# Holding the expert dot products' row operand in PSUM banks 4 and 5, with the PSUM job rotation cut to four banks from the second half's layer-0 FFN transposes on

A Trainium2 kernel in raw Bass, reviewed for correctness before it was run.

## The reference

~~~python
import jax, jax.numpy as jnp
from jax import lax
import numpy as np
D_MODEL = 1024
BATCH = 1
SEQ = 512
DEPTH = 2
DEC_BATCH = 8
DEC_SEQ = 1
PAST_LEN = 1024
PAGE_SIZE = 128
N_EVEN = (DEPTH + 1) // 2
N_ODD = DEPTH // 2
D_CONV = D_MODEL // 2
CONV_W = 3
N_HEADS_B = 8
HEAD_DIM_B = (D_MODEL // 2) // N_HEADS_B
D_ATT = N_HEADS_B * HEAD_DIM_B
DILATED_PAIRS = ((128, 1), (512, 4), (2048, 16))
WINDOW_MAX = max(w for w, _ in DILATED_PAIRS)
ATT_BLOCK = 128
NEG_INF = -1e30
POOL_WINDOWS = (2, 4, 8, 16)
POOL_GROUP = D_MODEL // len(POOL_WINDOWS)
POOL_STATE = max(POOL_WINDOWS) - 1
PEER_HEADS = 8
PEER_QDIM = 256
PEER_HALF = PEER_QDIM // 2
N_KEYS = 128
N_EXPERTS = N_KEYS * N_KEYS
PEER_TOPK = 16
PEER_CHUNK = 256
NORM_EPS = 1e-6
kernel_name = 'hybrid_conv_dilated_pool_peer_step'
def rms_norm(x, g):
    x32 = x.astype(jnp.float32)
    r = lax.rsqrt(jnp.mean(x32 * x32, axis=-1, keepdims=True) + NORM_EPS)
    return (x32 * r).astype(x.dtype) * g
def split_projection(h, w_in):
    p = h @ w_in
    cuts = [D_CONV, 2 * D_CONV, 3 * D_CONV, 3 * D_CONV + D_ATT, 3 * D_CONV + 2 * D_ATT]
    return jnp.split(p, cuts, axis=-1)
def gated_short_conv(gate_b, u_hist, conv_w):
    T = gate_b.shape[1]
    y = conv_w[0] * u_hist[:, 0:T]
    for i in range(1, CONV_W):
        y = y + conv_w[i] * u_hist[:, i:i + T]
    return gate_b * y
def to_heads(t):
    return t.reshape(t.shape[0], t.shape[1], N_HEADS_B, HEAD_DIM_B)
def dilated_branch_prompt(q, k, v, window, dil):
    b, S, H, hd = q.shape
    n_back = window // dil
    L = S // dil
    nb = -(-L // ATT_BLOCK)
    pad_end = nb * ATT_BLOCK - L
    def residues(t):
        return t.reshape(b, L, dil, H, hd).transpose(0, 2, 1, 3, 4).reshape(b * dil, L, H, hd)
    qb = jnp.pad(residues(q), ((0, 0), (0, pad_end), (0, 0), (0, 0))).reshape(b * dil, nb, ATT_BLOCK, H, hd)
    def band(t):
        tb = jnp.pad(residues(t), ((0, 0), (ATT_BLOCK, pad_end), (0, 0), (0, 0)))
        tb = tb.reshape(b * dil, nb + 1, ATT_BLOCK, H, hd)
        return jnp.concatenate([tb[:, :-1], tb[:, 1:]], axis=2)
    kb, vb = band(k), band(v)
    s = jnp.einsum('bnqhd,bnkhd->bnhqk', qb, kb)
    qi = jnp.arange(ATT_BLOCK)[:, None]
    ki = jnp.arange(2 * ATT_BLOCK)[None, :]
    dist = qi + ATT_BLOCK - ki
    key_pos = (jnp.arange(nb) * ATT_BLOCK - ATT_BLOCK)[:, None, None] + ki[None]
    mask = ((dist >= 0) & (dist <= n_back))[None] & (key_pos >= 0)
    s = jnp.where(mask[None, :, None], s, NEG_INF)
    m = jnp.max(s, axis=-1, keepdims=True)
    p = jnp.exp(s - m)
    den = jnp.sum(p, axis=-1)
    o = jnp.einsum('bnhqk,bnkhd->bnqhd', p, vb) / den.transpose(0, 1, 3, 2)[..., None]
    lse = (m[..., 0] + jnp.log(den)).transpose(0, 1, 3, 2)
    o = o.reshape(b * dil, nb * ATT_BLOCK, H, hd)[:, :L]
    lse = lse.reshape(b * dil, nb * ATT_BLOCK, H)[:, :L]
    o = o.reshape(b, dil, L, H, hd).transpose(0, 2, 1, 3, 4).reshape(b, S, H, hd)
    lse = lse.reshape(b, dil, L, H).transpose(0, 2, 1, 3).reshape(b, S, H)
    return o, lse
def dilated_branch_sample(q, k_all, v_all, window, dil, wb):
    T = q.shape[1]
    n_back = window // dil
    idx = wb + jnp.arange(T)[:, None] - jnp.arange(n_back + 1)[None, :] * dil
    valid = idx >= 0
    idx = jnp.maximum(idx, 0)
    kg = k_all[:, idx]
    vg = v_all[:, idx]
    s = jnp.einsum('bthd,btjhd->bhtj', q, kg)
    s = jnp.where(valid[None, None], s, NEG_INF)
    m = jnp.max(s, axis=-1, keepdims=True)
    p = jnp.exp(s - m)
    den = jnp.sum(p, axis=-1)
    o = jnp.einsum('bhtj,btjhd->bthd', p, vg) / den.transpose(0, 2, 1)[..., None]
    lse = (m[..., 0] + jnp.log(den)).transpose(0, 2, 1)
    return o, lse
def combine_branches(branches):
    o = jnp.stack([br[0] for br in branches])
    lse = jnp.stack([br[1] for br in branches])
    wts = jax.nn.softmax(lse, axis=0)
    return jnp.sum(wts[..., None] * o, axis=0)
def even_mixer_prompt(h, w_in, conv_w, w_out):
    b, S, _ = h.shape
    gate_b, gate_c, xv, q, k, v = split_projection(h, w_in)
    u_hist = jnp.pad(gate_c * xv, ((0, 0), (CONV_W - 1, 0), (0, 0)))
    y_a = gated_short_conv(gate_b, u_hist, conv_w)
    q, k, v = to_heads(q), to_heads(k), to_heads(v)
    qf = q.astype(jnp.float32) * HEAD_DIM_B ** -0.5
    kf, vf = k.astype(jnp.float32), v.astype(jnp.float32)
    y_b = combine_branches([dilated_branch_prompt(qf, kf, vf, w, d) for w, d in DILATED_PAIRS])
    y_b = y_b.reshape(b, S, D_ATT).astype(h.dtype)
    out = jnp.concatenate([y_a, y_b], axis=-1) @ w_out
    wb = min(WINDOW_MAX, S)
    return out, u_hist[:, -(CONV_W - 1):], k[:, S - wb:], v[:, S - wb:]
def even_mixer_sample(h, conv_state, k_state, v_state, w_in, conv_w, w_out):
    b, T, _ = h.shape
    gate_b, gate_c, xv, q, k, v = split_projection(h, w_in)
    u_hist = jnp.concatenate([conv_state.astype(h.dtype), gate_c * xv], axis=1)
    y_a = gated_short_conv(gate_b, u_hist, conv_w)
    q, k, v = to_heads(q), to_heads(k), to_heads(v)
    wb = k_state.shape[1]
    k_all = jnp.concatenate([k_state.astype(h.dtype), k], axis=1)
    v_all = jnp.concatenate([v_state.astype(h.dtype), v], axis=1)
    qf = q.astype(jnp.float32) * HEAD_DIM_B ** -0.5
    kf, vf = k_all.astype(jnp.float32), v_all.astype(jnp.float32)
    y_b = combine_branches([dilated_branch_sample(qf, kf, vf, w, d, wb) for w, d in DILATED_PAIRS])
    y_b = y_b.reshape(b, T, D_ATT).astype(h.dtype)
    out = jnp.concatenate([y_a, y_b], axis=-1) @ w_out
    return out, u_hist[:, -(CONV_W - 1):], k_all[:, -wb:], v_all[:, -wb:]
def pool_mix(u, pool_w, pool_b, pool_scale, n_out):
    b, L, _ = u.shape
    u32 = u.astype(jnp.float32)
    csum = jnp.concatenate([jnp.zeros_like(u32[:, :1]), jnp.cumsum(u32, axis=1)], axis=1)
    rows = jnp.arange(1, L + 1, dtype=jnp.float32)
    groups = []
    for g, w in enumerate(POOL_WINDOWS):
        c = csum[:, :, g * POOL_GROUP:(g + 1) * POOL_GROUP]
        lagged = jnp.pad(c[:, :L + 1 - w], ((0, 0), (w - 1, 0), (0, 0)))
        mean = (c[:, 1:] - lagged) / jnp.minimum(rows, w)[None, :, None]
        groups.append(mean - u32[:, :, g * POOL_GROUP:(g + 1) * POOL_GROUP])
    y = jnp.stack(groups, axis=2)[:, L - n_out:].astype(u.dtype)
    y = jnp.einsum('btgc,gcd->btgd', y, pool_w) + pool_b
    return y.reshape(b, n_out, D_MODEL) * pool_scale
def peer_ffn(h, wq, subkeys, u_tab, v_tab):
    b, T, D = h.shape
    n = b * T
    chunk = min(PEER_CHUNK, n)
    n_chunks = -(-n // chunk)
    hc = jnp.pad(h.reshape(n, D), ((0, n_chunks * chunk - n), (0, 0))).reshape(n_chunks, chunk, D)
    sk = subkeys.astype(jnp.float32)
    def retrieve(hb):
        q = (hb @ wq).astype(jnp.float32).reshape(chunk, PEER_HEADS, 2, PEER_HALF)
        s = jnp.einsum('nhcd,hckd->nhck', q, sk)
        sv, si = lax.top_k(s, PEER_TOPK)
        cand = (sv[:, :, 0, :, None] + sv[:, :, 1, None, :]).reshape(chunk, PEER_HEADS, PEER_TOPK * PEER_TOPK)
        cs, ci = lax.top_k(cand, PEER_TOPK)
        i1 = jnp.take_along_axis(si[:, :, 0], ci // PEER_TOPK, axis=-1)
        i2 = jnp.take_along_axis(si[:, :, 1], ci % PEER_TOPK, axis=-1)
        expert = i1 * N_KEYS + i2
        g = jax.nn.softmax(cs, axis=-1)
        act = jax.nn.gelu(jnp.einsum('nd,nhkd->nhk', hb, u_tab[expert]).astype(jnp.float32), approximate=False)
        return jnp.einsum('nhk,nhkd->nd', (g * act).astype(hb.dtype), v_tab[expert])
    out = lax.map(retrieve, hc)
    return out.reshape(n_chunks * chunk, D)[:n].reshape(b, T, D)
def setup_inputs(seed: int = 0) -> dict:
    key = jax.random.key(seed)
    ks = jax.random.split(key, 20)
    f32 = jnp.float32
    wb = min(WINDOW_MAX, PAST_LEN)
    def nrm(k, shape, scale):
        return jax.random.normal(k, shape, f32) * scale
    return {
        'x_prompt': nrm(ks[0], (BATCH, SEQ, D_MODEL), 1.0),
        'x_sample': nrm(ks[1], (DEC_BATCH, DEC_SEQ, D_MODEL), 1.0),
        'state_conv': nrm(ks[2], (N_EVEN, DEC_BATCH, CONV_W - 1, D_CONV), 1.0),
        'state_win_k': nrm(ks[3], (N_EVEN, DEC_BATCH, wb, N_HEADS_B, HEAD_DIM_B), 1.0),
        'state_win_v': nrm(ks[4], (N_EVEN, DEC_BATCH, wb, N_HEADS_B, HEAD_DIM_B), 1.0),
        'state_pool': nrm(ks[5], (N_ODD, DEC_BATCH, POOL_STATE, D_MODEL), 1.0),
        'norm_mix': 1.0 + nrm(ks[6], (DEPTH, D_MODEL), 0.1),
        'w_in_ab': nrm(ks[7], (N_EVEN, D_MODEL, 3 * D_CONV + 3 * D_ATT), D_MODEL ** -0.5),
        'conv_w': nrm(ks[8], (N_EVEN, CONV_W, D_CONV), 0.5),
        'w_out_ab': nrm(ks[9], (N_EVEN, D_CONV + D_ATT, D_MODEL), (D_CONV + D_ATT) ** -0.5),
        'pool_w': nrm(ks[10], (N_ODD, len(POOL_WINDOWS), POOL_GROUP, POOL_GROUP), POOL_GROUP ** -0.5),
        'pool_b': nrm(ks[11], (N_ODD, len(POOL_WINDOWS), POOL_GROUP), 0.01),
        'pool_scale': 1.0 + nrm(ks[12], (N_ODD, D_MODEL), 0.1),
        'norm_ffn': 1.0 + nrm(ks[13], (DEPTH, D_MODEL), 0.1),
        'peer_wq': nrm(ks[14], (DEPTH, D_MODEL, PEER_HEADS * PEER_QDIM), D_MODEL ** -0.5),
        'peer_subkeys': nrm(ks[15], (DEPTH, PEER_HEADS, 2, N_KEYS, PEER_HALF), PEER_HALF ** -0.5),
        'peer_u': nrm(ks[16], (DEPTH, N_EXPERTS, D_MODEL), D_MODEL ** -0.5),
        'peer_v': nrm(ks[17], (DEPTH, N_EXPERTS, D_MODEL), 0.2),
        'norm_final': 1.0 + nrm(ks[18], (D_MODEL,), 0.1),
    }
def reference(x_prompt, x_sample, state_conv, state_win_k, state_win_v, state_pool,
              norm_mix, w_in_ab, conv_w, w_out_ab, pool_w, pool_b, pool_scale,
              norm_ffn, peer_wq, peer_subkeys, peer_u, peer_v, norm_final):
    xp, xs = x_prompt, x_sample
    conv_p, conv_s, wk_p, wk_s, wv_p, wv_s, pool_p, pool_s = [], [], [], [], [], [], [], []
    for l in range(DEPTH):
        hp = rms_norm(xp, norm_mix[l])
        hs = rms_norm(xs, norm_mix[l])
        if l % 2 == 0:
            e = l // 2
            op, cp, kp, vp = even_mixer_prompt(hp, w_in_ab[e], conv_w[e], w_out_ab[e])
            osm, cs, ksm, vsm = even_mixer_sample(hs, state_conv[e], state_win_k[e], state_win_v[e],
                                                  w_in_ab[e], conv_w[e], w_out_ab[e])
            conv_p.append(cp); conv_s.append(cs)
            wk_p.append(kp); wk_s.append(ksm)
            wv_p.append(vp); wv_s.append(vsm)
        else:
            o = l // 2
            op = pool_mix(hp, pool_w[o], pool_b[o], pool_scale[o], hp.shape[1])
            pool_p.append(hp[:, -POOL_STATE:])
            hcat = jnp.concatenate([state_pool[o].astype(hs.dtype), hs], axis=1)
            osm = pool_mix(hcat, pool_w[o], pool_b[o], pool_scale[o], hs.shape[1])
            pool_s.append(hcat[:, -POOL_STATE:])
        xp = xp + op
        xs = xs + osm
        xp = xp + peer_ffn(rms_norm(xp, norm_ffn[l]), peer_wq[l], peer_subkeys[l], peer_u[l], peer_v[l])
        xs = xs + peer_ffn(rms_norm(xs, norm_ffn[l]), peer_wq[l], peer_subkeys[l], peer_u[l], peer_v[l])
    y_prompt = rms_norm(xp, norm_final)
    y_sample = rms_norm(xs, norm_final)
    return (y_prompt, y_sample, jnp.stack(conv_p), jnp.stack(conv_s), jnp.stack(wk_p), jnp.stack(wk_s),
            jnp.stack(wv_p), jnp.stack(wv_s), jnp.stack(pool_p), jnp.stack(pool_s))
_drawn_inputs = setup_inputs
def setup_inputs(seed=0):
    import zlib
    import numpy as np
    out = dict(_drawn_inputs(seed))
    spreads = {}
    factors = {'pool_b': 6.141}
    for name, (base, spread) in spreads.items():
        noise = np.random.default_rng([zlib.crc32(name.encode()), seed]).standard_normal(out[name].shape)
        drawn = base * np.exp(spread * noise) if base else spread * noise
        out[name] = __import__('jax').numpy.asarray(drawn.astype(out[name].dtype))
    for name, factor in factors.items():
        out[name] = (out[name] * factor).astype(out[name].dtype)
    return out
~~~

## The kernel before

This version passed the check below.

Parts that the change does not touch are left out, as marked.

~~~python
import concourse.bass as bass
from concourse import mybir
from concourse.alu_op_type import AluOpType as ALU
from contextlib import ExitStack
import math
f32 = mybir.dt.float32
u32 = mybir.dt.uint32
i32 = mybir.dt.int32
ACT = mybir.ActivationFunctionType
AX = mybir.AxisListType
P = 128
D = 1024
KD = D // P
SEQ = 512
T = SEQ // P
B = 8
L = 2
NH = 8
HD = 64
DA = NH * HD
CA = DA // P
PAST = 1024
PH = 8
HC = 2 * PH
NK = 128
NE = NK * NK
TOP = 16
EPS = 1e-6
NEG = -1e30
LOWEST = -3.0e38
POOL_W = (2, 4, 8, 16)
NG = len(POOL_W)
GW = D // NG
PS = max(POOL_W) - 1
WC = P
NW = 3
BT = T // 2
BN = BT * P
HT_N = BN + B
NB = 5
ACC_BANK = 6
U_SLOTS = 5
V_SLOTS = 8
DIAGS = 4
SETS = 4
PAIRS = TOP // 2
LOW = PH * B
SAMPLE_ROWS = 65
LOC = (P, P, SAMPLE_ROWS)
TASKS = T * PH + 1
NORMS = ((1, 2, 0), (1, 2, 0), (3, 4), (3, 4), (1, 2), (1, 2), (3, 4, 0), (3, 4, 0), (1,), (2,), (3,), (4,), (0,))
FINAL = 8
def has_sample(l, b):
    return (l, b) in ((0, 0), (1, 1))
def pieces(l, b):
    out = []
    e = 4 * l + 2 * b
    def norm(e):
        out.extend([(("squares", e), 2), (("normed", e), 2)])
    def transposed(e):
        for j in range(BT):
            for half in range(2):
                out.append((("hT", e, j, half), 1))
        if has_sample(l, b):
            out.append((("hT", e, "s", 0), 1))
    norm(e)
    if (l, b) == (0, 0):
        transposed(e)
        out.append((("small",), 1))
# ... lines 70 to 152 left out
EARLY = 4
def opening():
    todo = pieces(0, 0)
    n = [piece for piece, _ in todo].index(("sc", 0, 0, EARLY - 1)) + 1
    return [piece for piece, _ in todo[:n]], todo[n:]
AHEAD = TOP // 2
HALF = TOP // 2
def searched_at(task):
    return (task - 1) * TOP - AHEAD
def agenda():
    found = {}
    def spread(todo, start, end):
        scale = (end - start) / sum(n for _, n in todo)
        at = float(start)
        for piece, n in todo:
            found.setdefault(math.floor(at), []).append(piece)
            at += n * scale
    spread(opening()[1], -TOP, 1.5 * TOP)
    for l, b, start, queries, end in ((0, 1, 1.5 * TOP, 12 * TOP, 19 * TOP), (1, 0, 19 * TOP, 27 * TOP, TASKS * TOP),
                                      (1, 1, TASKS * TOP, 43 * TOP, 50 * TOP)):
        todo = pieces(l, b)
        n = [piece for piece, _ in todo].index(("q", l, b, 0))
        spread(todo[:n], start, queries)
        spread(todo[n:], queries, end)
    for at, todo in found.items():
        for piece in todo:
            if piece[0] == "sc":
                l, b, hc = piece[1:]
                assert at + TOP + 1 < searched_at(l * TASKS + b * BT * PH + hc // 2), piece
    return found
AGENDA = agenda()
# ... lines 184 to 190 left out
CLOSING = closing()
def is_sample(tau):
    return tau % TASKS == T * PH
def steps(tau):
    return PAIRS if is_sample(tau) else TOP
def first(tau):
    return tau * TOP - tau // TASKS * (TOP - PAIRS)
def places(tau, k):
    n = TOP // steps(tau)
    return range(k * n, (k + 1) * n)
def jobs_of(piece):
    kind = piece[0]
    if kind in ("hT", "p", "v", "kn", "wo", "wt", "skT", "pp", "pps", "pl", "q", "sc"):
        return [piece]
    if kind == "small":
        return [("conv_state",), ("conv_w",)]
    if kind == "own":
        return [("kns",), ("qns",)]
    if kind == "tails":
        return [("us",)] if piece[1] == 0 else [("utail",)]
    if kind == "attend":
        b, m = piece[1:]
        out = []
        if m + 1 < BT * NH:
            out.append(("s", b, m + 1))
        if 0 <= m < BT * NH:
            out.append(("pT", b, m))
        if m >= 1 and (m - 1) % NH == NH - 1:
            out.append(("yT", b, (m - 1) // NH))
        return out
    if kind in ("qrep", "so"):
        return [piece]
    if kind == "weights":
        return [("ssT",), ("spT",)]
    return []
def all_pieces():
    return [piece for l in range(L) for b in range(2) for piece, _ in pieces(l, b)]
def chunk_list():
    return [piece for piece in all_pieces() if piece[0] in ("p", "v", "wo", "q")]
def psum_jobs():
    names = [job for piece in all_pieces() for job in jobs_of(piece)]
    return {name: (i % NB, i // NB) for i, name in enumerate(names)}
def build(nc, x_prompt, x_sample, state_conv, state_win_k, state_win_v, state_pool, norm_mix, w_in_ab,
          conv_w, w_out_ab, pool_w, pool_b, pool_scale, norm_ffn, peer_wq, peer_subkeys, peer_u, peer_v,
          norm_final, y_prompt, y_sample, conv_prompt, conv_sample, win_k_prompt, win_k_sample,
          win_v_prompt, win_v_sample, pool_prompt, pool_sample):
    JOBS = psum_jobs()
    ctx = ExitStack()
    with ctx:
        def sb(name, shape, dt=f32):
            return ctx.enter_context(nc.sbuf_tensor(name, shape, dt))
        def sem(name):
            return ctx.enter_context(nc.semaphore(name))
        X = sb("X", [P, T + 1, D])
        H = sb("H", [P, (T + 1) * D])
        Hv = H[:, :].rearrange("p (s d) -> p s d", d=D)
        HT = sb("HT", [P, KD, HT_N])
        SC = sb("SC", [P, T * HC * NK + 2 * NK])
        RING = sb("RING", [P, (U_SLOTS + V_SLOTS) * D])
        WCH = sb("WCH", [P, NW, KD, WC])
        KT = sb("KT", [P, CA, SEQ])
        VN = sb("VN", [P, T, DA])
        YT = sb("YT", [P, KD, HT_N])
        SKT = sb("SKT", [P, HC, NK])
        G = sb("G", [P, D])
        hrep = sb("hrep", [P, D])
        ident = sb("ident", [P, P])
        COUNT = sb("COUNT", [P, T, P])
        MASKED = sb("MASKED", [P, T, P])
        POOL_CUR = sb("POOL_CUR", [P, NG, P])
        POOL_PREV = sb("POOL_PREV", [P, NG, P])
        POOL_FIRST = sb("POOL_FIRST", [P, NG, P])
        POOL_STATE_M = sb("POOL_STATE_M", [P, NG, B])
        POOL_NEW_M = sb("POOL_NEW_M", [P, NG, B])
# ... lines 265 to 279 left out
        W = sb("W", [P, 4 * 2 * NK])
# ... lines 281 to 299 left out
        gate = sb("gate", [P, SETS, TOP])
        u_rows = RING[:, 0:U_SLOTS * D].rearrange("p (s d) -> p s d", d=D)
        v_rows = RING[:, U_SLOTS * D:].rearrange("p (s d) -> p s d", d=D)
        KV = 3 * DA
        kv = RING[:, 0:2 * KV].rearrange("p (a t n) -> p a t n", a=2, t=3)
# ... lines 305 to 318 left out
        UW = BN + 2
# ... lines 320 to 324 left out
        Y = SC[:, o:o + 2 * DA].rearrange("p (a n) -> p a n", a=2)
        S = H[:, 3 * D:4 * D].rearrange("p (a n) -> p a n", a=2)
        PT = H[:, 4 * D:5 * D].rearrange("p (a n) -> p a n", a=2)
        utail = S[:, 0, :]
        YTf = YT[:, :, :].rearrange("p k n -> p (k n)")
        qp = YTf[:, 0:2 * HT_N].rearrange("p (a n) -> p a n", a=2)
        sc_s = YTf[:, 2 * HT_N:2 * HT_N + 4 * NK].rearrange("p (a c k) -> p a c k", a=2, c=2)
        pT = [SC[:, b * BT * HC * NK:b * BT * HC * NK + BT * D].rearrange("p (t c n) -> p t c n", t=BT, c=KD)
              for b in range(2)]
        prev_rows = YTf[:, 2 * HT_N + 4 * NK:2 * HT_N + 4 * NK + D]
        poolw = KT[:, :, :].rearrange("p c n -> p (c n)").rearrange("p (g k n) -> p g k n", g=NG, k=2)
        pscale = VN[:, 0:2, :].rearrange("p a n -> p (a n)")
        pbias = VN[:, 2:4, :].rearrange("p a n -> p (a n)")
        HTf = HT[:, :, :].rearrange("p k n -> p (k n)")
        sk_nat1 = HTf[:, 0:HC * P].rearrange("p (h d) -> p h d", h=HC)
        pstate = HTf[:, 0:D]
        SCt = SC[:, 0:T * HC * NK].rearrange("p (t h k) -> p t h k", t=T, h=HC)
        sc64 = SC[:, T * HC * NK:T * HC * NK + 2 * NK]
        sel = W[:, :].rearrange("p (b n) -> p b n", b=B)
        dist = COUNT[:, :, :].bitcast(i32)
        tplus1 = cand[:, 0:P]
        window = cand[:, P:2 * P]
        POOL_STEPS = 8 + 5 * NG
        o += 2 * DA
        S_all = SC[:, o:o + 3 * B * NH].rearrange("p (t b h) -> p t b h", t=3, b=B)
        o += 3 * B * NH
        SP_ = SC[:, o:o + 2 * P + SAMPLE_ROWS]
        o += 2 * P + SAMPLE_ROWS
        SPT = SC[:, o:o + 3 * B * NH].rearrange("p (t n) -> p t n", t=3)
        assert o + 3 * B * NH <= T * HC * NK
        CHUNKS = chunk_list()
        PSUM = ctx.enter_context(nc.psum_tensor("PSUM", [P, 8, 512], f32))
        bank_full = [sem(f"bank_full{b}") for b in range(NB)]
        bank_emptied = [sem(f"bank_emptied{b}") for b in range(NB)]
        x_loaded = sem("x_loaded")
        x2_loaded = sem("x2_loaded")
        g_loaded = sem("g_loaded")
        small_loaded = sem("small_loaded")
        sk_loaded = sem("sk_loaded")
        w_loaded = [sem(f"w_loaded{n}") for n in range(NW)]
        kv_loaded = [sem(f"kv_loaded{n}") for n in range(2)]
        pool_loaded = sem("pool_loaded")
        sample_moved = [sem(f"sample_moved{n}") for n in range(2)]
        hrep_moved = sem("hrep_moved")
        own_stored = sem("own_stored")
        tail_stored = sem("tail_stored")
        state_loaded = sem("state_loaded")
        stored = sem("stored")
        pool_stored = sem("pool_stored")
        kstage_stored = [sem(f"kstage_stored{n}") for n in range(2)]
        cache_copied = [sem(f"cache_copied{n}") for n in range(2)]
        pool_consts = sem("pool_consts")
        consts = sem("consts")
        dve_chain = sem("dve_chain")
        squares_ready = sem("squares_ready")
        root_ready = sem("root_ready")
        rows_normed = sem("rows_normed")
        kv_cleared = sem("kv_cleared")
        max_ready = sem("max_ready")
        exp_ready = sem("exp_ready")
# ... lines 385 to 392 left out
        sexp_ready = sem("sexp_ready")
        u_landed = [sem(f"u_landed{s}") for s in range(U_SLOTS)]
        v_landed = [sem(f"v_landed{s}") for s in range(V_SLOTS)]
        prev_saved = sem("prev_saved")
        u_freed = sem("u_freed")
        v_freed = sem("v_freed")
        idx_ready = sem("idx_ready")
# ... lines 400 to 405 left out
        def bank(name):
            return PSUM[:, JOBS[name][0], :]
        def wait_full(eng, name):
            b, use = JOBS[name]
            eng.wait_ge(bank_full[b], use + 1)
        def emptied(ins, name):
            ins.then_inc(bank_emptied[JOBS[name][0]], 1)
        def wait_emptied(eng, name):
            b, use = JOBS[name]
            eng.wait_ge(bank_emptied[b], use + 1)
        def task(l, i, h):
            return l * TASKS + i * PH + h
        def sample_task(l):
# ... lines 419 to 421 left out
        def rows_by(e, n=None):
            return sum(len(slots) for slots in NORMS[:e]) + (len(NORMS[e]) if n is None else n)
        def wait_chunk(eng, piece):
            n = CHUNKS.index(piece)
            eng.wait_ge(w_loaded[n % NW], 16 * (n // NW + 1))
            return WCH[:, n % NW, :, :]
        block = ctx.enter_context(nc.Block())
        @block.sync
        def _(sp):
# ... lines 431 to 434 left out
            def load_chunk(n):
                piece = CHUNKS[n]
                if piece[0] == "p":
                    src = w_in_ab[0, "bcxqk".index(piece[2]) * CA + piece[3]]
                elif piece[0] == "v":
                    src = w_in_ab[0, 5 * CA + piece[2]]
# ... lines 441 to 462 left out
            def front(piece):
                kind = piece[0]
                if piece in CHUNKS and CHUNKS.index(piece) + NW < len(CHUNKS):
                    wait_full(sp, piece)
                    load_chunk(CHUNKS.index(piece) + NW)
                if kind == "normed":
                    load_norm(piece[1] + 1)
# ... lines 470 to 497 left out
                if kind == "sc" and has_sample(*piece[1:3]) and piece[3] % 2 == 1:
                    h = piece[3] // 2
                    wait_emptied(sp, piece)
                    for at in (0, LOW):
                        sp.dma_start(sc64[at + h * B:at + (h + 1) * B, :], sc_s[0:B, h % 2, :, :].rearrange("p c k -> p (c k)")).then_inc(sample_moved[h % 2], 16)
                if kind == "scored" and has_sample(*piece[1:3]):
                    for h in range(2 * PH):
                        sp.dma_start(hrep[h * B:(h + 1) * B, :], Hv[0:B, 0, :]).then_inc(hrep_moved, 16)
                if piece == ("squares", 4):
                    wait_emptied(sp, ("yT", 1, BT - 1))
# ... lines 508 to 516 left out
                if piece == ("normed", 6):
                    sp.dma_start(pool_prompt[0, 0, :, :], Hv[P - PS:P, T, :]).then_inc(pool_stored, 16)
                    sp.dma_start(pool_sample[0, :, PS - 1, :], Hv[0:B, 0, :]).then_inc(pool_stored, 16)
            for t in range(BT):
                sp.dma_start(X[:, t + 1, :], x_prompt[0, t * P:(t + 1) * P, :]).then_inc(x_loaded, 16)
# ... lines 522 to 535 left out
            for t in range(T):
                sp.wait_ge(rows_normed, rows_by(FINAL + t))
                store(y_prompt[0, t * P:(t + 1) * P, :], Hv[:, t + 1, :])
            sp.wait_ge(rows_normed, rows_by(FINAL + T))
            store(y_sample.rearrange("b s d -> (b s) d"), Hv[0:B, 0, :])
            sp.wait_ge(stored, stores[0])
            sp.wait_ge(pool_stored, 32)
# ... lines 543 to 548 left out
        def _(pool):
# ... lines 550 to 567 left out
            step(nc.gpsimd.memset(POOL_STATE_M[:], 1.0))
            for g, w in enumerate(POOL_W):
                keep(POOL_CUR[:, g, :], 0, -1, [[1, P]])
                keep(POOL_CUR[:, g, :], w - 1, 1, [[-1, P]])
# ... lines 572 to 578 left out
            for src, out in ((state_win_k, win_k_sample), (state_win_v, win_v_sample)):
                for b in range(B):
# ... lines 581 to 586 left out
                    n += 1
            def gather(rows, slots, table, landed, tau, k):
                use = first(tau) + k
                at = pidx[:, k:k + 1] if is_sample(tau) else idx[:, tau % SETS, k:k + 1]
                pool.indirect_dma_start(
                    rows[:, use % slots, :], None, table.rearrange("l e d -> (l e) d"),
                    bass.IndirectOffsetOnAxis(ap=at, axis=0),
                ).then_inc(landed[use % slots], 16)
            def gather_u(tau, k):
                pool.wait_ge(u_freed, first(tau) + k + 1)
                gather(u_rows, U_SLOTS, peer_u, u_landed, tau, k)
            def gather_v(tau, k):
                if k % 2 == 0:
                    pool.wait_ge(v_freed, first(tau) + k + 2)
                gather(v_rows, V_SLOTS, peer_v, v_landed, tau, k)
            pool.wait_ge(idx_ready, 1)
            for k in range(TOP):
                gather_u(0, k)
            for tau in range(L * TASKS):
                follows = tau + 1 < L * TASKS
                if follows:
                    pool.wait_ge(idx_ready, tau + 2)
                for place in range(TOP):
                    if follows and place in [places(tau + 1, k)[0] for k in range(steps(tau + 1))]:
                        gather_u(tau + 1, place * steps(tau + 1) // TOP)
                    if place in [places(tau, k)[-1] for k in range(steps(tau))]:
                        gather_v(tau, place * steps(tau) // TOP)
        @block.tensor
        def _(pe):
            opened = []
            def open_bank(name):
                b, use = JOBS[name]
                assert len(opened) == use * NB + b, name
                opened.append(name)
                if use:
                    pe.wait_ge(bank_emptied[b], use)
                return PSUM[:, b, :]
            def close_bank(ins, name):
                ins.then_inc(bank_full[JOBS[name][0]], 1)
            def transposes(name, width, pieces):
                out = open_bank(name)
                for n, src in enumerate(pieces):
                    rows, cols = src.shape
                    last = nc.tensor.transpose(out[0:cols, n * width:n * width + rows], src, ident[0:rows, 0:rows])
                close_bank(last, name)
            def chunks(row, n=4):
                return [row[:, c * P:(c + 1) * P] for c in range(n)]
            def wait_rows(l, b, e):
                for j in range(BT):
                    for half in range(2):
                        wait_emptied(pe, ("hT", e, j, half))
                if has_sample(l, b):
                    wait_emptied(pe, ("hT", e, "s", 0))
            def across(piece, width, rows=HT):
                w = wait_chunk(pe, piece)
                out = open_bank(piece)
                for k in range(KD):
                    last = nc.tensor.matmul(out[:, 0:width], w[:, k, :], rows[:, k, 0:width],
                                            start=(k == 0), stop=(k == KD - 1))
                close_bank(last, piece)
            def along(piece, rows, tiles, sample):
                w = wait_chunk(pe, piece)
                out = open_bank(piece)
                for j in range(tiles + sample):
                    m = P if j < tiles else B
                    for k in range(KD):
                        last = nc.tensor.matmul(out[0:m, j * P:(j + 1) * P], rows[:, k, j * P:j * P + m], w[:, k, :],
                                                start=(k == 0), stop=(k == KD - 1))
                close_bank(last, piece)
# ... lines 656 to 662 left out
            def weighted(b, m):
# ... lines 664 to 668 left out
                for kt in range(t + 1):
                    last = nc.tensor.matmul(PSUM[:, 5, h * HD:(h + 1) * HD], PT[:, m % 2, kt * P:(kt + 1) * P],
                                            VN[:, kt, h * HD:(h + 1) * HD], start=(kt == 0), stop=(kt == t))
                last.then_inc(y_done, 1)
# ... lines 673 to 683 left out
            def gather_heads(b):
                wait_emptied(pe, ("so", b))
                for c in range(CA):
                    last = nc.tensor.matmul(PSUM[:, 6, c * B + b:c * B + b + 1],
                                            masked[b % 2][0:NH, c * P:(c + 1) * P], ones[0:NH, :], start=True, stop=True)
                last.then_inc(sy_done, 1)
# ... lines 690 to 719 left out
            def pooled(b, j, half):
                t = b * BT + j
                out = open_bank(("pp", b, j, half))
                before = prev_rows if (b, j) == (1, 0) else Hv[:, t, :]
                for c in range(4):
                    ch = 4 * half + c
                    g = ch * P // GW
                    cols = slice(ch * P, (ch + 1) * P)
                    o_ = out[:, c * P:(c + 1) * P]
                    last = nc.tensor.matmul(o_, Hv[:, t + 1, cols], (POOL_CUR if t else POOL_FIRST)[:, g, :],
                                            start=True, stop=(t == 0))
                    if t:
# ... lines 732 to 735 left out
            def pooled_sample():
                pe.wait_ge(state_loaded, 16)
                out = open_bank(("pps",))
                for ch in range(KD):
                    g = ch * P // GW
                    o_ = out[:, ch * B:(ch + 1) * B]
                    nc.tensor.matmul(o_, pstate[0:B * PS, ch * P:(ch + 1) * P], POOL_STATE_M[0:B * PS, g, :],
                                     start=True, stop=False)
                    last = nc.tensor.matmul(o_, Hv[0:B, 0, ch * P:(ch + 1) * P], POOL_NEW_M[0:B, g, :],
                                            start=False, stop=True)
                close_bank(last, ("pps",))
# ... lines 747 to 760 left out
            def front(piece):
                kind = piece[0]
                if kind == "hT":
                    e, j, half = piece[1:]
                    if j == "s":
                        pe.wait_ge(rows_normed, rows_by(e))
                        transposes(piece, B, chunks(Hv[0:B, 0, :], KD))
                    else:
                        pe.wait_ge(rows_normed, rows_by(e, j + 1))
                        slot = NORMS[e][j]
                        transposes(piece, P, chunks(Hv[:, slot, half * 512:(half + 1) * 512]))
                if kind == "small":
                    pe.wait_ge(small_loaded, 32)
# ... lines 774 to 852 left out
                if kind == "sc":
# ... lines 854 to 860 left out
                    close_bank(last, piece)
            def accumulate(k, tau, n, out_n, opens, closes, bank0=ACC_BANK):
                use = first(tau) + k
                pe.wait_ge(v_landed[use % V_SLOTS], 16 * (use // V_SLOTS + 1))
                pe.wait_ge(diag_ready, use + 1)
                for half in range(2):
                    last = nc.tensor.matmul(PSUM[0:out_n, bank0 + half, :], diag[0:n, k % DIAGS, 0:out_n],
# ... lines 868 to 901 left out
        def _(act):
# ... lines 903 to 990 left out
            def activate(tau, half):
                n = steps(tau) // 2
                part = slice(half * n, (half + 1) * n)
                act.wait_ge(u_freed, first(tau) + (half + 1) * n + U_SLOTS)
                nc.scalar.activation(act_h[:, tau % SETS, part], dots[:, tau % SETS, part], ACT.Gelu).then_inc(gelu_done, 1)
            def diagonal(tau, k):
                if 2 * k % steps(tau) == 0:
                    act.wait_ge(gate_ready, 2 * tau + 2 * k // steps(tau) + 1)
                selector, n = (sel_b[:], B) if is_sample(tau) else (ident[:], P)
                act.wait_ge(v_freed, first(tau) + k + 1 + V_SLOTS - DIAGS)
                nc.scalar.activation(diag[:, k % DIAGS, 0:n], selector, ACT.Copy,
                                     scale=gate[:, tau % SETS, k:k + 1]).then_inc(diag_ready, 1)
# ... lines 1003 to 1028 left out
        def _(dve):
# ... lines 1030 to 1034 left out
            V = nc.vector
            def squares(e):
# ... lines 1037 to 1042 left out
                dve.wait_ge(dve_chain, chain["n"])
                V.tensor_scalar(ss[:], ss[:], 1.0 / D, EPS, ALU.mult, ALU.add).then_inc(squares_ready, 1)
            def normed_rows(e):
                dve.wait_ge(root_ready, e + 1)
# ... lines 1047 to 1149 left out
            def counted(b, m):
# ... lines 1151 to 1154 left out
                V.tensor_tensor_reduce(out=S[:, m % 2, 0:n], in0=S[:, m % 2, 0:n],
                                       in1=COUNT[:, T - 1 - t:T, :].rearrange("p a b -> p (a b)"), scale=1.0, scalar=0.0,
                                       op0=ALU.mult, op1=ALU.add, accum_out=den[:, t % 2, h:h + 1]).then_inc(probs_ready, 1)
            def attention_normed(t):
                dve.wait_ge(probs_ready, (t + 1) * NH)
# ... lines 1160 to 1170 left out
            def sample_scored(b):
# ... lines 1172 to 1178 left out
                V.tensor_reduce(S_all[:, :, b, :], prod.rearrange("p (t h d) -> p t h d", t=3, h=NH), AX.X,
                                ALU.add).then_inc(k_scored, 1)
            def sample_weights():
                R = B * NH
                NS = 2 * P + SAMPLE_ROWS
# ... lines 1184 to 1188 left out
                wait_emptied(dve, ("ssT",))
                step(V.tensor_reduce(sden[0:R, :], SP_[0:R, 0:NS], AX.X, ALU.add))
                step(V.reciprocal(srden[0:R, :], sden[0:R, :]))
                V.tensor_scalar(SP_[0:R, 0:NS], SP_[0:R, 0:NS], srden[0:R, :], None, ALU.mult).then_inc(sprobs_ready, 1)
# ... lines 1193 to 1205 left out
            def sample_gathered():
                dve.wait_ge(sy_done, B)
                V.tensor_copy(YT[:, CA:2 * CA, BN:HT_N],
                              PSUM[:, 6, 0:CA * B].rearrange("p (c b) -> p c b", c=CA)).then_inc(sy_moved, 1)
            def projected(b, j, half):
                piece = ("wt", b, j, half)
                slot, n = (0, B) if j == "s" else (b * BT + j + 1, P)
                row = X[0:n, slot, half * 512:(half + 1) * 512]
                wait_full(dve, piece)
                emptied(V.tensor_tensor(row, bank(piece)[0:n, :], row, ALU.add), piece)
                if half:
                    wait_emptied(dve, ("wt", b, j, 0))
                    wait_emptied(dve, ("wt", b, j, 1))
            def pool_added(b, j, half):
# ... lines 1220 to 1224 left out
                dve.wait_ge(pool_loaded, 48)
                step(V.tensor_tensor(out, out, pbias[0:n, cols], ALU.add))
                step(V.tensor_tensor(out, out, pscale[0:n, cols], ALU.mult))
                emptied(V.tensor_tensor(X[0:n, s, cols], out, X[0:n, s, cols], ALU.add), piece)
                wait_emptied(dve, piece)
            def key_scores(l, b, hc):
# ... lines 1231 to 1235 left out
                if has_sample(l, b):
                    if h >= 2 or l:
                        dve.wait_ge(sample_moved[h % 2], 32 * (PH // 2 * l + h // 2))
                    last = V.tensor_copy(sc_s[0:B, h % 2, hc % 2, :], bank(piece)[0:B, BN:BN + NK])
                emptied(last, piece)
            def front(piece):
# ... lines 1242 to 1276 left out
                if piece == ("mixed", 0):
                    dve.wait_ge(rows_normed, rows_by(4))
                    V.tensor_copy(prev_rows, Hv[:, BT, :]).then_inc(prev_saved, 1)
                    dve.wait_ge(prev_saved, 1)
                if kind == "sc":
                    key_scores(*piece[1:])
            def search(part, src, st, offset, paired):
# ... lines 1284 to 1299 left out
                if part == 5:
                    step(V.max_index(si[:, 1, 8:16], sv[:, 1, 8:16], scw[:, 1, :]))
                    step(V.tensor_tensor(sums, sv[:, 0, :].unsqueeze(2).to_broadcast([P, TOP, TOP]),
                                         sv[:, 1, :].unsqueeze(1).to_broadcast([P, TOP, TOP]), ALU.add))
                if part == 6:
                    step(V.max(cs[:, st, 0:8], cand))
# ... lines 1306 to 1322 left out
                if part == 12:
                    step(V.tensor_reduce(picked[:], onehot[:], AX.X, ALU.add))
                    step(V.tensor_scalar(picked[:, 0, :], picked[:, 0, :], float(NK), float(offset), ALU.mult, ALU.add))
                if part == 13 and paired:
                    V.tensor_tensor(pidx[0:LOW, :], pairs(picked[:, 0, :], True), pairs(picked[:, 1, :], True), ALU.add)
                    V.tensor_tensor(pidx[LOW:P, :], pairs(picked[:, 0, :], False), pairs(picked[:, 1, :], False),
                                    ALU.add).then_inc(idx_ready, 1)
                elif part == 13:
                    V.tensor_tensor(idx[:, st, :], picked[:, 0, :], picked[:, 1, :], ALU.add).then_inc(idx_ready, 1)
            def product(tau, row, k):
                round_, s = divmod(first(tau) + k, U_SLOTS)
                dve.wait_ge(u_landed[s], 16 * (round_ + 1))
                V.tensor_tensor_reduce(out=u_rows[:, s, :], in0=u_rows[:, s, :], in1=row, scale=1.0, scalar=0.0,
                                       op0=ALU.mult, op1=ALU.add,
                                       accum_out=dots[:, tau % SETS, k:k + 1]).then_inc(u_freed, 1)
            def pairs(ap, low):
                return ap.rearrange("p (j two) -> p j two", two=2)[0:LOW, :, 0] if low else \
                    ap.rearrange("p (j two) -> p j two", two=2)[LOW:P, :, 1]
            def weigh(tau, half):
                st, n = tau % SETS, steps(tau) // 2
                part = slice(half * n, (half + 1) * n)
                if half == 0:
                    dve.wait_ge(gates_exp, tau + 1)
                    step(V.reciprocal(rsum[:, tau % 2:tau % 2 + 1], exsum[:, st:st + 1]))
                    if is_sample(tau):
                        V.tensor_copy(pex[0:LOW, :], pairs(ex[:, st, :], True))
                        step(V.tensor_copy(pex[LOW:P, :], pairs(ex[:, st, :], False)))
                weights = pex[:, part] if is_sample(tau) else ex[:, st, part]
                dve.wait_ge(gelu_done, 2 * tau + half + 1)
                V.scalar_tensor_tensor(out=gate[:, st, part], in0=weights, scalar=rsum[:, tau % 2:tau % 2 + 1],
                                       in1=act_h[:, st, part], op0=ALU.mult, op1=ALU.mult).then_inc(gate_ready, 1)
            Xf = X[:, :, :].rearrange("p s d -> p (s d)")
            def add_unit(tau, at, n=P, bank0=ACC_BANK):
                dve.wait_ge(v_freed, V_SLOTS + first(tau))
                for half in range(2):
                    row = Xf[0:n, at + half * 512:at + half * 512 + 512]
                    last = V.tensor_tensor(row, PSUM[0:n, bank0 + half, :], row, ALU.add)
                last.then_inc(acc_added, 1)
            NT = 2 * NK
            def search_step(at):
                n, part = divmod(at, TOP)
                l, place = divmod(n, TASKS)
                if n >= L * TASKS:
                    return
                if part == 0:
                    if place == T * PH:
                        sample_placed(l)
                    elif place % (BT * PH) < PH:
                        h = place % PH
                        wait_emptied(dve, ("sc", l, place // (BT * PH), 2 * h))
                        wait_emptied(dve, ("sc", l, place // (BT * PH), 2 * h + 1))
                search(part, SC[:, place * NT:(place + 1) * NT], n % SETS, l * NE, place == T * PH)
            def between(tau, k):
                if k == 2 and tau:
                    weigh(tau - 1, 1)
                if k == 10:
                    weigh(tau, 0)
                search_step((tau + 1) * TOP + k + AHEAD)
                for piece in AGENDA.get((tau - 1) * TOP + k - 1, ()):
                    front(piece)
                for piece in CLOSING.get((tau - 1, k), ()):
                    front(piece)
            def tile_unit(l, i):
                for h in range(PH):
                    tau = task(l, i, h)
                    for k in range(TOP):
                        product(tau, Hv[:, i + 1, :], k)
                        between(tau, k)
                    if h == 0 and i:
                        add_unit(tau, i * D)
                    elif h == 0 and l:
                        add_unit(tau, 0, B)
            dve.wait_ge(x_loaded, 16 * (BT + 1))
            for piece in opening()[0]:
                front(piece)
                if piece == ("sc", 0, 0, 1):
                    for j in range(4):
                        wait_emptied(dve, ("skT", 0, j))
                    dve.wait_ge(own_stored, 48)
                    dve.sem_inc(u_freed, U_SLOTS)
                if piece[0:3] == ("sc", 0, 0) and piece[3] >= 1:
                    for at in range(6 * (piece[3] - 1), 6 * piece[3] if piece[3] + 1 < EARLY else TOP):
                        search_step(at)
            for at in range(TOP, TOP + AHEAD):
                search_step(at)
            for l in range(L):
                for i in range(T):
                    tile_unit(l, i)
                tau = sample_task(l)
                dve.wait_ge(hrep_moved, 32 * PH * (l + 1))
                for k in range(PAIRS):
                    product(tau, hrep[:], k)
                    for place in places(tau, k):
                        between(tau, place)
                if l == L - 1:
                    weigh(tau, 1)
                add_unit(sample_task(l), T * D)
            dve.wait_ge(acc_added, unit(1, T))
            squares(FINAL + T - 1)
            normed_rows(FINAL + T - 1)
            add_unit(L * TASKS, 0, B, 0)
            dve.wait_ge(acc_added, unit(1, T + 1))
            squares(FINAL + T)
            normed_rows(FINAL + T)
_INS = ["x_prompt", "x_sample", "state_conv", "state_win_k", "state_win_v", "state_pool", "norm_mix", "w_in_ab",
        "conv_w", "w_out_ab", "pool_w", "pool_b", "pool_scale", "norm_ffn", "peer_wq", "peer_subkeys", "peer_u",
        "peer_v", "norm_final"]
_OUTS = [("y_prompt", (1, SEQ, D)), ("y_sample", (B, 1, D)), ("conv_prompt", (1, 1, 2, DA)),
         ("conv_sample", (1, B, 2, DA)), ("win_k_prompt", (1, SEQ, DA)), ("win_k_sample", (1, B, PAST, DA)),
         ("win_v_prompt", (1, SEQ, DA)), ("win_v_sample", (1, B, PAST, DA)),
         ("pool_prompt", (1, 1, PS, D)), ("pool_sample", (1, B, PS, D))]
def kernel(**inputs):
    import numpy as _np
    import concourse.bacc as _bacc
    from concourse.bass_utils import run_bass_kernel_spmd as _run
    nc = _bacc.Bacc("TRN2", target_bir_lowering=False, num_devices=1)
    arrays, args = {}, []
    for name in _INS:
        a = _np.ascontiguousarray(inputs[name])
        if name in ("state_win_k", "state_win_v"):
            a = a.reshape(1, B, PAST, DA)
        if name in ("w_in_ab", "w_out_ab", "peer_wq"):
            a = _np.ascontiguousarray(a.reshape(len(a), KD, P, -1, WC).transpose(0, 3, 2, 1, 4))
        if name == "peer_subkeys":
            a = _np.ascontiguousarray(a.transpose(0, 3, 1, 2, 4)).reshape(L, NK, HC, NK)
# ... lines 1448 to 1450 left out
        args.append(nc.dram_tensor(f"in_{name}", a.shape, mybir.dt.from_np(a.dtype), kind="ExternalInput").ap())
    for name, shape in _OUTS:
        args.append(nc.dram_tensor(f"out_{name}", shape, f32, kind="ExternalOutput").ap())
# ... lines 1454 to 1462 left out
~~~

## The change

The VectorE dot products between gathered expert rows and the normed token row used to read both inputs from SBUF. The change copies the token row (or the replicated sample row) once per tile into two PSUM banks and lets all of that tile's products read it there, so only the gathered row comes from SBUF. To free the banks, the rotating PSUM jobs use five banks up to the second half's FFN transposes of layer 0 and four afterwards. Bank 5 is free once the prompt attention has ended. Tiles 0 and 1 of layer 0, which run before that point, keep reading SBUF.

~~~diff
--- before.py
+++ after.py
@@ -38,8 +38,9 @@
 BN = BT * P
 HT_N = BN + B
 NB = 5
 ACC_BANK = 6
+ROW_BANK = 4
 U_SLOTS = 5
 V_SLOTS = 8
 DIAGS = 4
 SETS = 4
@@ -228,9 +229,16 @@
 def chunk_list():
     return [piece for piece in all_pieces() if piece[0] in ("p", "v", "wo", "q")]
 def psum_jobs():
     names = [job for piece in all_pieces() for job in jobs_of(piece)]
-    return {name: (i % NB, i // NB) for i, name in enumerate(names)}
+    cut = names.index(("hT", 3, 0, 0))
+    uses, jobs = [0] * NB, {}
+    at = -1
+    for i, name in enumerate(names):
+        at = (at + 1) % (NB if i < cut else NB - 1)
+        jobs[name] = (at, uses[at])
+        uses[at] += 1
+    return jobs
 def build(nc, x_prompt, x_sample, state_conv, state_win_k, state_win_v, state_pool, norm_mix, w_in_ab,
           conv_w, w_out_ab, pool_w, pool_b, pool_scale, norm_ffn, peer_wq, peer_subkeys, peer_u, peer_v,
           norm_final, y_prompt, y_sample, conv_prompt, conv_sample, win_k_prompt, win_k_sample,
           win_v_prompt, win_v_sample, pool_prompt, pool_sample):
@@ -353,8 +361,9 @@
         SPT = SC[:, o:o + 3 * B * NH].rearrange("p (t n) -> p t n", t=3)
         assert o + 3 * B * NH <= T * HC * NK
         CHUNKS = chunk_list()
         PSUM = ctx.enter_context(nc.psum_tensor("PSUM", [P, 8, 512], f32))
+        row = PSUM[:, ROW_BANK:ROW_BANK + 2, :].rearrange("p a n -> p (a n)")
         bank_full = [sem(f"bank_full{b}") for b in range(NB)]
         bank_emptied = [sem(f"bank_emptied{b}") for b in range(NB)]
         x_loaded = sem("x_loaded")
         x2_loaded = sem("x2_loaded")
@@ -615,9 +624,9 @@
         def _(pe):
             opened = []
             def open_bank(name):
                 b, use = JOBS[name]
-                assert len(opened) == use * NB + b, name
+                assert use == sum(JOBS[other][0] == b for other in opened), name
                 opened.append(name)
                 if use:
                     pe.wait_ge(bank_emptied[b], use)
                 return PSUM[:, b, :]
@@ -1354,10 +1363,10 @@
             Xf = X[:, :, :].rearrange("p s d -> p (s d)")
             def add_unit(tau, at, n=P, bank0=ACC_BANK):
                 dve.wait_ge(v_freed, V_SLOTS + first(tau))
                 for half in range(2):
-                    row = Xf[0:n, at + half * 512:at + half * 512 + 512]
-                    last = V.tensor_tensor(row, PSUM[0:n, bank0 + half, :], row, ALU.add)
+                    rows = Xf[0:n, at + half * 512:at + half * 512 + 512]
+                    last = V.tensor_tensor(rows, PSUM[0:n, bank0 + half, :], rows, ALU.add)
                 last.then_inc(acc_added, 1)
             NT = 2 * NK
             def search_step(at):
                 n, part = divmod(at, TOP)
@@ -1382,12 +1391,18 @@
                     front(piece)
                 for piece in CLOSING.get((tau - 1, k), ()):
                     front(piece)
             def tile_unit(l, i):
+                source = Hv[:, i + 1, :]
+                if l or i >= BT:
+                    wait_emptied(dve, [name for name in JOBS if JOBS[name][0] == ROW_BANK][-1])
+                    dve.wait_ge(u_freed, first(task(l, i, 0)) + U_SLOTS)
+                    step(V.tensor_copy(row, source))
+                    source = row
                 for h in range(PH):
                     tau = task(l, i, h)
                     for k in range(TOP):
-                        product(tau, Hv[:, i + 1, :], k)
+                        product(tau, source, k)
                         between(tau, k)
                     if h == 0 and i:
                         add_unit(tau, i * D)
                     elif h == 0 and l:
@@ -1409,10 +1424,12 @@
                 for i in range(T):
                     tile_unit(l, i)
                 tau = sample_task(l)
                 dve.wait_ge(hrep_moved, 32 * PH * (l + 1))
+                dve.wait_ge(u_freed, first(tau) + U_SLOTS)
+                step(V.tensor_copy(row, hrep[:]))
                 for k in range(PAIRS):
-                    product(tau, hrep[:], k)
+                    product(tau, row, k)
                     for place in places(tau, k):
                         between(tau, place)
                 if l == L - 1:
                     weigh(tau, 1)
~~~

## The check

The check is the build for the chip, then a run in the instruction-level simulator with its race detector on. The run must end, and the outputs must be finite and agree with the reference within bounds. The ways it can end:

A. it passes
B. a data race: two accesses to the same memory (SBUF, PSUM or DRAM) that nothing orders, a PSUM bank conflict among them
C. a semaphore race: a wait that different increments can meet, or an increment or clear that is not ordered with a wait and can change what the wait sees
D. deadlock or hang: instructions wait on each other for ever, whether the build finds the cycle, the simulator stops, or the run times out
E. NaN or inf turns up in an output or on the way
F. wrong values: finite, but they differ from the reference by more than the check allows
G. a read of memory that was never written or still holds another tile's data, or an access out of bounds
H. the build refuses the kernel: no space, an operand or instruction that the hardware rules do not allow, or a check of the builder such as low-precision accumulation
I. the chip stops the program with an error

## The review, before the run

**Bank 4, rotation jobs against the row.** Before `cut`, `at` and `uses` reproduce the old `(i % NB, i // NB)`. From `("hT", 3, 0, 0)` on, `(at + 1) % 4` gives only banks 0 to 3, even when the last bank was 4 (5 % 4 = 1). `uses[at]` continues per bank, so `pe.wait_ge(bank_emptied[b], use)` stays exact. The new assert checks the same thing per bank.

DVE waits `wait_emptied` on the last bank-4 job before writing, which is the final value of `bank_emptied[4]`. This cannot hang. Tile 2 starts at tau 16, after DVE has served agenda index 14\*16+14 = 238. Every (0,1) piece before the queries lies below 12\*16 = 192.

**Bank 5.** The visible user is `weighted`, `PSUM[:, 5, h*HD:...]`, for prompt attention. All of it precedes the output projection and therefore the cut. The output projection depends on yT, which depends on the normalised attention. DVE then waits on the `wt` jobs, so the old accesses are ordered before the copy. `gather_heads` uses bank 6, accumulation uses 6 and 7, and the last sample unit uses 0 and 1. None of them touches 4 or 5.

**Row write after earlier reads.** `u_freed` starts at 5 and gains 1 per product. At tile (0,2), 256 products are done, and the wait is `first(16) + 5` = 261, so all must have completed. At the layer-0 sample task it is 512 + 5. At (1,0), `first(33)` = 528 − 8 = 520 = 512 + 8. All are exact and reachable.

**Row read after write.** The copy goes through `step`, the same `dve_chain` helper that orders dependent DVE operations elsewhere. Products therefore follow a completed copy.

**Sources.** `Hv[:, i + 1, :]` was read at this same place by the first product. Its norm is ordered through hT, q, sc and the search waits. `hrep` is copied after the unchanged `hrep_moved` wait. The SBUF reads now end earlier, so later overwrites of H and hrep remain safe.

**Four banks instead of five: deadlock.** PE opening job n now needs the job four back rather than five. The visible post-cut pieces map to single jobs; the pairs s/pT/yT in `attend`, `own`, `small` and `weights` come earlier. DVE serves an agenda index about 17 steps after its number, which appears to be one step behind PE. The tightest wait is `add_unit`, which needs the previous task's accumulation. It would need five or more jobs in one index to block. Queries and scores spread over 96 to 112 steps, well under one piece per step.

**Lost PE waits at the cut.** PE no longer reopens bank 4, so it loses that implicit wait. The last bank-4 job should be a late `wo` or `wt`. The data path through `wt`, X, the norm and `rows_normed` still reaches PE.

**Operands.** `row` merges two contiguous 512-column banks into [128, 1024] fp32, matching `u_rows[:, s, :]`. The product has one PSUM input and one SBUF input. The Trainium skill's "PSUM — Partial Sum Buffer" allows one PSUM tensor input on VectorE and 4-byte writes. "Advanced Engine Details and Errata" allows one instruction to read several PSUM banks. All 128 partitions are written before any read: hrep gets 16 × 8 rows.

**Names.** `row` is a free variable in `tile_unit`, and the local in `add_unit` was renamed. `product` takes it as a parameter.

**Numerics.** An fp32 copy does not change values, and the reduction order is unchanged.

**Least trusted place.** The four-bank rotation inside the interleaved agenda deserves the least trust, followed by a possible use of bank 5 in code not shown. Nothing visible supports either failure.

Chances: A 86, B 4, C 1, D 4, E 0.5, F 1.5, G 1, H 1.5, I 0.5.

Forecast: A

## The result

The version passed the check. It also gave the right result on a Trainium2 chip.

## An earlier try

An earlier version of this change failed with a data race:

~~~text
RaceCondition: Single-core race (core 0)
WRITE(PSUM) without proper synchronization with prior op READ(PSUM) which is DVE instruction #4557, but this WRITE is only synchronized with DVE instructions through #4547.
Prior Instruction I-25684 : DVE TENSOR_TENSOR_REDUCE wait:S[u_landed1]>=3312 out=[dt.float32@RING_set+1024:[[13312, 128], [1, 1024]], dt.float32@dots_set+15:[[64, 128], [1, 1]]] in=[dt.float32@RING_set+1024:[[13312, 128], [1, 1024]], dt.float32@PSUM_set+2048:[[4096, 128], [1, 1024]], 0, 1] isa_opcode=174 verify=True op_name=TENSOR_TENSOR_REDUCE rd1_en=True subdim=0 shape=CustomDveShape.TTSS imm2=0.0 row=1 perf_max=0 stateful=False 
Current Instruction I-25686 : DVE TensorCopy wait:S[hrep_moved]>=512 out=[dt.float32@PSUM_set+2048:[[4096, 128], [1, 1024]]] in=[dt.float32@hrep_set:[[1024, 128], [1, 1024]]]  update:S[dve_chain]++1
~~~

From that version to this one:

~~~diff
--- before.py
+++ after.py
@@ -1389,18 +1389,19 @@
                 search_step((tau + 1) * TOP + k + AHEAD)
                 for piece in AGENDA.get((tau - 1) * TOP + k - 1, ()):
                     front(piece)
                 for piece in CLOSING.get((tau - 1, k), ()):
                     front(piece)
             def tile_unit(l, i):
                 source = Hv[:, i + 1, :]
                 if l or i >= BT:
                     wait_emptied(dve, [name for name in JOBS if JOBS[name][0] == ROW_BANK][-1])
+                    dve.wait_ge(u_freed, first(task(l, i, 0)) + U_SLOTS)
                     step(V.tensor_copy(row, source))
                     source = row
                 for h in range(PH):
                     tau = task(l, i, h)
                     for k in range(TOP):
                         product(tau, source, k)
                         between(tau, k)
                     if h == 0 and i:
                         add_unit(tau, i * D)
@@ -1418,18 +1419,19 @@
                     for at in range(6 * (piece[3] - 1), 6 * piece[3] if piece[3] + 1 < EARLY else TOP):
                         search_step(at)
             for at in range(TOP, TOP + AHEAD):
                 search_step(at)
             for l in range(L):
                 for i in range(T):
                     tile_unit(l, i)
                 tau = sample_task(l)
                 dve.wait_ge(hrep_moved, 32 * PH * (l + 1))
+                dve.wait_ge(u_freed, first(tau) + U_SLOTS)
                 step(V.tensor_copy(row, hrep[:]))
                 for k in range(PAIRS):
                     product(tau, row, k)
                     for place in places(tau, k):
                         between(tau, place)
                 if l == L - 1:
                     weigh(tau, 1)
                 add_unit(sample_task(l), T * D)
             dve.wait_ge(acc_added, unit(1, T))
~~~

## Which parts matter

Each of these was run through the same check:

- the change without its part at lines 1389 to 1414 (from `product(tau, Hv[:, i + 1, :], k)`) of the kernel before: passed the check

## Why

The riskiest access is the overwrite of `row` while products of the previous tile may still be reading it. Both run on VectorE, but program order there is not treated as ordering. The earlier try decides this. Without the two `u_freed` waits it failed with a data race on PSUM.

The report can be placed by counting. The copy waits `S[hrep_moved]>=512`, which is `32 * PH * (l + 1)` for l = 1, so it is the layer-1 sample copy. The read waits `S[u_landed1]>=3312`, so `round_` is 206, slot 1, use 206 × 5 + 1 = 1031. It writes `dots_set+15`, so set 0 and k = 15. Then `first(tau)` is 1016 and tau is 64, the last task of tile 3 in layer 1. It is the last product before the copy.

That place had little else to lean on. At tau 64, k = 15, `search_step` receives 65 × 16 + 15 + 8 = 1063. Task 66 does not exist, so it returns; for tau 64 this holds from k = 8 on. The agenda has also ended, since its last range ends at 50 × 16 = 800 and the index served is 1022. This probably explains why that copy was the one reported, though what `CLOSING` serves there is not printed. Which earlier copies were ordered by other waits is not settled.

The repair is exact. `product` adds 1 to `u_freed` on completion, after a starting `dve.sem_inc(u_freed, U_SLOTS)`. At the layer-1 sample copy, `first(65) + U_SLOTS` is 1032 + 5 = 1037, the value only when all 1032 earlier products have ended. A target one lower would leave the last product unordered (not run). A target one higher could never be met, because the next product stands after the wait (not run). At tile (0,2) no product has read `row` yet, so there the wait closes no such hazard. Dropping the wait at a single place was not run.

The write before the reads is ordered by `step(V.tensor_copy(row, source))`. The body of `step` is not printed, but the check accepted its ordering.

The row must not meet a rotating job in bank 4. After `cut`, `at` runs over 0 to 3, so the last bank-4 job is fixed and `wait_emptied` on it covers all earlier ones. DVE reaches tile 2 only after serving agenda index 238, while layer 0's second-half pieces before the queries lie below 192. An earlier start for the copy could stall DVE on a bank that its own later work must empty (not run).

Bank 5 was used by `weighted`, which belongs to prompt attention and is upstream of the cut through the output projection. That path is partly unprinted; the pass supports it.

The rotation keeps its counts because `uses[at]` grows per bank and `open_bank` asserts that same count. The old assertion, `len(opened) == use * NB + b`, would stop the build once bank 4 is skipped (not run).

The run with lines 1389 to 1414 left out also passed. Read as base line numbers, that removes both product substitutions and the sample's wait and copy, so the products read SBUF again; the tile copies into `row`, inserted before line 1389, stay. It shows that the four-bank rotation stands without the PSUM reads, and that those reads are not needed for correctness. It does not test the `u_freed` waits, because in it no product reads `row`.

## On a chip

The version gave the right result on a Trainium2 chip, so no fault showed there; whether reading the row from PSUM gains speed is not shown. The Trainium skill's "VectorE: DVE Perf Modes" reports stale reads on silicon where a VectorE operation reads what the one just before it wrote, with no semaphore between them. That bears on the products that follow the copy, which `step` orders. The race of the earlier try is a write after a read, which that measurement does not cover. Whether the earlier try would have gone wrong on a chip is not run.

## The review in hindsight

The forecast was right, and the step that decided it was "Row write after earlier reads". It counted `u_freed` as 5 plus one per product and matched it against `first(...) + U_SLOTS`. The earlier try shows that these two waits, taken together, separate a pass from a data race.

Two weaknesses remain. The review worked the numbers for tile (0,2), the layer-0 sample and tile (1,0), but not for the layer-1 sample, the copy that the earlier race report names. The same formula gives 1037 there, so the conclusion stands. At (0,2) the wait guards no earlier reader of `row`, so that example proved least.

It also placed the least trust in the four-bank rotation. The run with lines 1389 to 1414 left out supports the rotation, while the failure of the earlier try, closed in the version reviewed, lay at the overwrite of the row. The argument that five jobs in one index would be needed to block was an estimate from visible code, not a count of the whole agenda.

## What to carry to other kernels

When a buffer is refilled by the same engine that read it last, look for a wait that covers the completion of every earlier reader; program order was not accepted as ordering here. Count that wait at the final trip as well, where side work such as searches may have run out and no longer supply a wait by accident. When a bank is taken out of a rotation, recompute the per-bank use counts, check that the new owner waits until the bank's last job has been emptied, and look for other code that still uses the bank.
